# A change to a kernel

A Trainium2 kernel in Tile. Each change is traced through the code before it is run; then its result is given, and at the end why.

## The inputs

From the reference program:

~~~python
D_MODEL = 1024
BATCH = 1
SEQ = 256
DEPTH = 1
D_MIX = D_MODEL
N_MIXERS = 4
D_BRANCH = D_MIX // N_MIXERS
HEAD_DIM = 64
N_HEADS_BRANCH = D_BRANCH // HEAD_DIM
SSM_STATE = 64
SSM_GROUPS = 2
SSM_CONV = 4
SSM_CHUNK = 128
SSM_XBC = D_BRANCH + 2 * SSM_GROUPS * SSM_STATE
HGRN_CHUNK = 64
RET_CHUNK = 128
MOBA_BLOCK = 256
MOBA_TOPK = 3
MOBA_QBLOCK = 128
LN_EPS = 1e-5
RMS_EPS = 1e-6
DEEPNORM_ALPHA = (2.0 * DEPTH) ** 0.25
DEEPNORM_BETA = (8.0 * DEPTH) ** -0.25
SPLIT_SIZES = (D_BRANCH, SSM_XBC, N_HEADS_BRANCH,
               D_BRANCH, D_BRANCH, D_BRANCH, D_BRANCH,
               D_BRANCH, D_BRANCH, D_BRANCH, D_BRANCH,
               D_BRANCH, D_BRANCH, D_BRANCH, D_BRANCH)
N_IN = sum(SPLIT_SIZES)
kernel_name = "hymba_ssd_hgrn2_retnet_moba_deepnorm"
F32 = jnp.float32
_first_inputs = setup_inputs
_narrow_inputs = setup_inputs
~~~

The reference program's inputs, by name, type and shape:

~~~text
x: float32 [1, 256, 1024]
emb_ln_g: float32 [1024]
emb_ln_b: float32 [1024]
w_in: float32 [1, 1024, 3844]
ssd_conv_w: float32 [1, 4, 512]
ssd_conv_b: float32 [1, 512]
ssd_dt_bias: float32 [1, 4]
ssd_a_log: float32 [1, 4]
ssd_d: float32 [1, 4]
ssd_norm_w: float32 [1, 256]
hgrn_lb_logits: float32 [1, 256]
hgrn_norm_w: float32 [1, 256]
w_out: float32 [1, 1024, 1024]
ln_g: float32 [1, 1024]
ln_b: float32 [1, 1024]
~~~

## The kernel

This version passes the check below.

~~~python
import math
from contextlib import ExitStack
import numpy as np
import concourse.bass as bass
import concourse.tile as tile
from concourse import mybir
from concourse._compat import with_exitstack
F32 = mybir.dt.float32
F32R = mybir.dt.float32r
I32 = mybir.dt.int32
AF = mybir.ActivationFunctionType
ALU = mybir.AluOpType
AX = mybir.AxisListType
P = 128
SEQ = 256
DM = 1024
KT = DM // P
NT = SEQ // P
DB = 256
NH = 4
HD = 64
LN_EPS = 1e-5
RMS_EPS = 1e-6
ALPHA = 2.0 ** 0.25
QSCALE = HD ** -0.5
ORDER = [0, 3, 1, 2]
UNITS = [
    ("h_f", [(1028, 256)]),
    ("h_q", [(772, 256)]),
    ("h_i", [(1284, 256), (768, 4)]),
    ("m_q", [(2820, 256)]),
    ("m_k", [(3076, 256)]),
    ("xs", [(256, 256)]),
    ("bc", [(512, 256)]),
    ("zv", [(0, 256), (3332, 256)]),
    ("r_q", [(1796, 256)]),
    ("r_k", [(2052, 256)]),
    ("r_v", [(2308, 256)]),
    ("m_g", [(3588, 256)]),
    ("gg", [(1540, 256), (2564, 256)]),
]
PAIRS = ("zv", "gg")
NAMES = [n for n, _ in UNITS for _ in range(2 if n in PAIRS else 1)]
NU = len(NAMES)
UCOLS = {n: sum(c for _, c in cols) for n, cols in UNITS}
UOFF = {}
_o = 0
for _n, _ in UNITS:
    UOFF[_n] = _o
    _o += UCOLS[_n] * KT
W_FREE = _o
CHAN = ("h_f", "h_q", "xs", "bc", "m_q", "m_k", "r_q", "r_k", "m_g")
ROWS = [("dtb", 4), ("alog", 4), ("dsk", 8), ("snw", 256), ("hnw", 256),
        ("eg", 1024), ("eb", 1024), ("lg", 1024), ("lb", 1024)]
ROFF = {}
_o = 0
for _n, _c in ROWS:
    ROFF[_n] = (_o, _c)
    _o += _c
R_FREE = _o
R_SMALL = ROFF["eg"][0]
WARM = 3
OCOLS = [(0, 512, 1024), (0, 512, 768, 1024)]
C_EG, C_EB, C_CW, C_CB, C_LB = 0, 8, 16, 32, 36
C_FREE = 38
K_ID, K_TRI, K_UP, K_ONE2, K_EYE = 0, 128, 256, 384, 386
K_FREE = 450
def _consts():
    p = np.arange(P)
    k = np.zeros((P, K_FREE), np.float32)
    k[:, K_ID:K_ID + P] = np.eye(P)
    k[:, K_TRI:K_TRI + P] = p[:, None] <= p[None, :]
    k[:, K_UP:K_UP + P] = p[:, None] > p[None, :]
    k[:, K_ONE2] = p < 64
    k[:, K_ONE2 + 1] = p >= 64
    k[:, K_EYE:K_EYE + 64] = (p[:, None] % 64) == np.arange(64)[None, :]
    t = np.arange(SEQ, dtype=np.float64)
    gam = 1.0 - 2.0 ** (-5.0 - np.arange(NH))
    ret = np.zeros((P, 2, 2, SEQ), np.float32)
    for n in range(2):
        for hh in range(2):
            g = gam[2 * n + hh]
            ret[64 * hh:64 * hh + 64, 0, n, :] = g ** t
            ret[64 * hh:64 * hh + 64, 1, n, :] = QSCALE * g ** (-t)
    slopes = 2.0 ** (-8.0 * np.arange(1, NH + 1) / NH)
    ali = np.zeros((P, NH, 2, P), np.float32)
    rel = (p[:, None] - p[None, :]).astype(np.float64)
    for h in range(NH):
        ali[:, h, 0, :] = -slopes[h] * (rel + P)
        ali[:, h, 1, :] = np.where(rel >= 0, -slopes[h] * rel, -1e30)
    lev = np.zeros((P, 5, 64), np.int32)
    s = p % 64
    tt = np.arange(64)
    for i, m in enumerate((1, 2, 4, 8, 16)):
        lev[:, i, :] = ((s[:, None] // (2 * m)) == (tt[None, :] // (2 * m))) & (
            (s[:, None] // m) % 2 == 0) & ((tt[None, :] // m) % 2 == 1)
    return k, ret, ali, lev
@with_exitstack
def hybrid_layer(
    ctx: ExitStack,
    tc: tile.TileContext,
    x: bass.AP,
    w: bass.AP,
    wo: bass.AP,
    rows: bass.AP,
    chan: bass.AP,
    consts: bass.AP,
    ret_tab: bass.AP,
    ali_tab: bass.AP,
    lev_tab: bass.AP,
    out: bass.AP,
):
    nc = tc.nc
    PSUM = bass.MemoryType.PSUM
    cp = ctx.enter_context(tc.tile_pool(name="cp", bufs=1))
    wp = ctx.enter_context(tc.tile_pool(name="wp", bufs=1))
    sp = ctx.enter_context(tc.tile_pool(name="sp", bufs=1))
    pp = ctx.enter_context(tc.tile_pool(name="pp", bufs=8, space=PSUM))
    ctx.enter_context(tc.manual_schedule())
    def sb(shape, name, tag=None, dt=F32, bufs=1):
        return sp.tile(shape, dt, name=name, tag=tag or name, bufs=bufs)
    def bank(name):
        return pp.tile([P, 512], F32, tag="pp", name=name)
    def flat(t):
        return t.rearrange("p a b -> p (a b)")
    def heads(t):
        return t.rearrange("p (a d) -> p a d", d=HD)
    xt = [sb([P, DM], f"xt{T}") for T in range(NT)]
    ch = cp.tile([P, C_FREE], F32, name="ch")
    nc.scalar.dma_start(ch, chan)
    for T in range(NT):
        for c in range(0, DM, 512):
            nc.sync.dma_start(xt[T][:, c:c + 512], x[T * P:(T + 1) * P, c:c + 512])
    ck = cp.tile([P, K_FREE], F32, name="ck")
    ident = ck[:, K_ID:K_ID + P]
    tri = ck[:, K_TRI:K_TRI + P]
    one2 = ck[:, K_ONE2:K_ONE2 + 2]
    eye64 = ck[:, K_EYE:K_EYE + 64]
    mhalf = cp.tile([P, 8], F32, name="mhalf")
    nc.gpsimd.memset(mhalf, -0.5)
    nc.gpsimd.memset(ident, 1.0)
    nc.gpsimd.affine_select(out=ident, in_=ident, pattern=[[1, P]], compare_op=ALU.is_equal, fill=0.0,
                            base=0, channel_multiplier=-1)
    lnb = sb([P, 1], "lnb")
    nc.scalar.copy(lnb, mhalf[:, 0:1])
    warm = sb([P, 512], "warm", tag="att")
    nc.vector.memset(warm, 0.0)
    wb = bank("warm")
    for _ in range(WARM):
        nc.tensor.matmul(wb, warm[:, :P], warm, start=True, stop=True)
    e1 = sb([P, 2, SEQ], "e1")
    nc.gpsimd.memset(e1, 0.0)
    yh = sb([P, 8, P], "yh")
    nc.gpsimd.memset(yh, 0.0)
    names = NAMES + [f"wo{i}" for i in ORDER]
    raw, wlo, whi = {}, {}, {}
    SPENT_LO = {30: "ldec", 31: "mm", 32: "ra1", 33: "xc", 34: "xt0", 35: "xt1"}
    SPENT_HI = {36: "ra0", 37: "yh"}
    def load_w(i, j, parts=1):
        name = names[i]
        if i < NU:
            c = UCOLS[name]
            shape = [P, 2 if name in PAIRS else 4, c]
            o = UOFF[name] + (2 * (i - names.index(name)) + j) * shape[1] * c
            src = w[:, o:o + shape[1] * c].rearrange("p (k c) -> p k c", c=c)
        else:
            b = int(name[2:])
            shape = [P, 2, 512]
            src = wo[:, 2 * b:2 * b + 2, j * 512:j * 512 + 512]
        t = wp.tile(shape, F32, tag="raw", bufs=5, name=f"wr_{name}_{j}")
        st = shape[1] // parts
        for q in range(parts):
            r = slice(q * st, (q + 1) * st)
            nc.sync.dma_start(t[:, r, :], src[:, r, :])
        raw[i, j] = t
    def part_tile(i, j, kind, spent):
        shape = list(raw[i, j].shape)
        q = 2 * i + j
        if q in spent:
            return sb(shape, f"{kind}_{names[i]}_{j}", tag=spent[q], dt=F32R)
        return wp.tile(shape, F32R, tag=kind, bufs=6, name=f"{kind}_{names[i]}_{j}")
    def split_hi(i, j, parts=1, which=None, copy=nc.scalar.copy):
        t = raw[i, j]
        if (i, j) not in whi:
            whi[i, j] = part_tile(i, j, "whi", SPENT_HI)
        st = t.shape[1] // parts
        for q in which or range(parts):
            r = slice(q * st, (q + 1) * st)
            copy(whi[i, j][:, r, :], t[:, r, :])
    def split_lo(i, j, parts=1, which=None):
        t = raw[i, j]
        if (i, j) not in wlo:
            wlo[i, j] = part_tile(i, j, "wlo", SPENT_LO)
        st = t.shape[1] // parts
        for q in which or range(parts):
            r = slice(q * st, (q + 1) * st)
            nc.vector.tensor_sub(wlo[i, j][:, r, :], t[:, r, :], whi[i, j][:, r, :].bitcast(F32))
    for i in range(2):
        for j in range(2):
            load_w(i, j)
    nc.sync.dma_start(ck[:, P:], consts[:, P:])
    lev = cp.tile([P, 5, 64], I32, name="lev")
    nc.sync.dma_start(lev, lev_tab)
    rw = cp.tile([P, R_SMALL], F32, name="rw")
    nc.sync.dma_start(rw, rows[:, 0:R_SMALL].to_broadcast([P, R_SMALL]))
    for j in range(2):
        load_w(2, j)
    def row(n):
        o, c = ROFF[n]
        return rw[:, o:o + c]
    def rsqrt_of(dst, src, scale, eps):
        nc.gpsimd.tensor_scalar(dst, src, scale, eps, op0=ALU.mult, op1=ALU.add)
        nc.gpsimd.tensor_tensor(dst, dst, mhalf[:, :dst.shape[1]], op=ALU.pow)
    xn = [sb([P, DM], f"xn{T}") for T in range(NT)]
    lmv = [sb([P, 2], f"lmv{T}") for T in range(NT)]
    lrs = [sb([P, 1], f"lrs{T}") for T in range(NT)]
    lst = [sb([P, 2, 6], f"lst{T}") for T in range(NT)]
    def ln_stats(T, hf):
        nc.vector.bn_stats(lst[T][:, hf, :], xt[T][:, hf * 512:hf * 512 + 512])
    def ln_scale(T):
        nc.vector.bn_aggr(lmv[T], lst[T])
        nc.vector.tensor_scalar(lrs[T], lmv[T][:, 1:2], LN_EPS, None, op0=ALU.add)
        nc.gpsimd.tensor_tensor(lrs[T], lrs[T], mhalf[:, :1], op=ALU.pow)
    ln_stats(0, 0)
    ln_stats(0, 1)
    ln_scale(0)
    ln_stats(1, 0)
    nc.vector.scalar_tensor_tensor(lnb, lmv[0][:, 0:1], -1.0, lrs[0], op0=ALU.mult, op1=ALU.mult)
    ln_stats(1, 1)
    ln_scale(1)
    for c in range(0, DM, 512):
        nc.scalar.activation(xn[0][:, c:c + 512], xt[0][:, c:c + 512], AF.Identity,
                             scale=lrs[0][:, 0:1], bias=lnb[:, 0:1])
    for c in range(0, DM, 256):
        nc.vector.tensor_scalar(xn[1][:, c:c + 256], xt[1][:, c:c + 256], lmv[1][:, 0:1],
                                lrs[1][:, 0:1], op0=ALU.subtract, op1=ALU.mult)
    split_hi(0, 0, 2)
    hhi = cp.tile([P, KT, SEQ], F32R, name="hhi")
    hlo = cp.tile([P, KT, SEQ], F32R, name="hlo")
    trp = [bank(f"tr{j}").rearrange("p (k t) -> p k t", k=2) for j in range(5)]
    trb = [trp[(k + 1) // 2][:, (k + 1) % 2, :] for k in range(KT)]
    for T in range(NT):
        for k in range(KT):
            nc.tensor.transpose(trb[k][:, T * P:(T + 1) * P], xn[T][:, k * P:(k + 1) * P],
                                ident)
    hfs = {}
    CASTS = {1: ((1, 0), (0,)), 4: ((0, 1), (0,)), 5: ((0, 1), (1,)), 6: ((1, 1), (0,)),
             7: ((1, 1), (1,))}
    def h_in(k):
        hf = hfs[k] = sb([P, SEQ], f"hf{k}", tag="hf", bufs=6)
        g, b = ch[:, C_EG + k:C_EG + k + 1], ch[:, C_EB + k:C_EB + k + 1]
        t = trb[k]
        if k == 0:
            nc.scalar.activation(hhi[:, k, :], t, AF.Identity, scale=g, bias=b)
            nc.vector.tensor_scalar(hf, t, g, b, op0=ALU.mult, op1=ALU.add)
            return
        nc.scalar.activation(hf, t, AF.Identity, scale=g, bias=b)
        if k in CASTS:
            split_hi(*CASTS[k][0], 2, CASTS[k][1])
        nc.vector.tensor_copy(hhi[:, k, :], hf)
        if k == 3:
            split_hi(1, 0, 2, (1,), nc.vector.tensor_copy)
        h_rest(k - 1)
        if k == KT - 1:
            h_rest(k)
    def h_rest(k):
        nc.vector.tensor_sub(hlo[:, k, :], hfs[k], hhi[:, k, :].bitcast(F32))
    for k in range(KT):
        h_in(k)
    ps_of, hq = {}, {}
    def first_units():
        ps = [[bank(f"pj_{names[i]}{n}")[:, :SEQ] for n in range(2)] for i in range(2)]
        for n in range(2):
            ps_of["h_f", n], hq[n] = ps[0][n], ps[1][n]
        def part(i, k, q):
            l = (whi, whi, wlo)[q][i, k // 4][:, k % 4]
            r = (hhi, hlo, hhi)[q]
            for n in range(2):
                nc.tensor.matmul(ps[i][n], l[:, n * P:(n + 1) * P], r[:, k, :],
                                 start=(k == 0 and q == 0), stop=(k == KT - 1 and q == 2))
        for k in range(KT + 2):
            for i, d, q in ((0, 0, 0), (0, 1, 1), (1, 1, 0), (1, 2, 1)):
                if 0 <= k - d < KT:
                    part(i, k - d, q)
        for i in range(2):
            for j in range(2):
                split_lo(i, j)
            for k in range(KT):
                part(i, k, 2)
    def project(slot):
        i, j = divmod(slot, 2)
        name = names[i]
        if name in PAIRS:
            p = slot - 2 * names.index(name)
            for T in range(NT):
                if p == 0:
                    ps_of[name, T] = bank(f"pj_{name}{T}")
                for k in range(2 * p, 2 * p + 2):
                    hi, lo = whi[i, j][:, k % 2, :], wlo[i, j][:, k % 2, :]
                    ts = slice(T * P, (T + 1) * P)
                    for q, (l, r) in enumerate(((hhi, hi), (hlo, hi), (hhi, lo))):
                        nc.tensor.matmul(ps_of[name, T], l[:, k, ts], r, start=(k == 0 and q == 0),
                                         stop=(k == KT - 1 and q == 2))
            return
        def wk(k):
            hi = whi[i, k // 4][:, k % 4]
            return hi, wlo[i, k // 4][:, k % 4]
        if name in CHAN:
            if j == 0:
                ps_of[name] = pp.tile([P, 2, SEQ], F32, tag="pp", name=f"pj_{name}")
            ps = ps_of[name][:, j, :]
            cs = slice(j * P, (j + 1) * P)
            def trip(k):
                hi, lo = wk(k)
                return ((hi[:, cs], hhi[:, k, :]), (hi[:, cs], hlo[:, k, :]),
                        (lo[:, cs], hhi[:, k, :]))
        else:
            if name == "h_i":
                ps_of[name, j] = bank(f"pj_h_i{j}")
                ps = ps_of[name, j][:, :UCOLS[name]]
            else:
                if j == 0:
                    ps_of[name] = pp.tile([P, NT, DB], F32, tag="pp", name=f"pj_{name}")
                ps = ps_of[name][:, j, :]
            ts = slice(j * P, (j + 1) * P)
            def trip(k):
                hi, lo = wk(k)
                return (hhi[:, k, ts], hi), (hlo[:, k, ts], hi), (hhi[:, k, ts], lo)
        seq = [(k, q) for k in range(KT) for q in range(3)]
        if slot < 6:
            seq.sort(key=lambda kq: kq[1] == 2)
        for n, (k, q) in enumerate(seq):
            l, r = trip(k)[q]
            nc.tensor.matmul(ps, l, r, start=(n == 0), stop=(n == len(seq) - 1))
    yhi = cp.tile([P, KT, SEQ], F32R, name="yhi")
    ylo = cp.tile([P, KT, SEQ], F32R, name="ylo")
    ytb = {}
    def y_transpose(y, idx):
        b = bank(f"yt{idx}").rearrange("p (a t) -> p a t", a=2)
        for j in range(2):
            for T in range(NT):
                nc.tensor.transpose(b[:, j, T * P:(T + 1) * P], y[:, T, j * P:(j + 1) * P], ident)
        ytb[idx] = b
    def y_split(idx):
        ks = slice(2 * idx, 2 * idx + 2)
        nc.scalar.copy(yhi[:, ks, :], ytb[idx])
        nc.vector.tensor_sub(ylo[:, ks, :], ytb[idx], yhi[:, ks, :].bitcast(F32))
    def hs(t, h, lo_, n_):
        r = 64 * (h % 2)
        return t[r:r + 64, h // 2, lo_:lo_ + n_]
    def vslice(v, T, h):
        return v[:, T, h * HD:(h + 1) * HD]
    def heads_av(b, T, pieces):
        for h in range(NH):
            pc_ = pieces(h)
            for i, (l, r) in enumerate(pc_):
                for c in range(2):
                    nc.tensor.matmul(b[c * 64:c * 64 + 64, T * 4 + h, :], l[:, c * 64:c * 64 + 64], r,
                                     start=(i == 0), stop=(i == len(pc_) - 1))
    f = sb([P, 2, SEQ], "f")
    kk = sb([P, 2, SEQ], "kk")
    A = sb([P, 2 * SEQ], "A")
    qk = sb([P, 2, SEQ], "qk", tag="s2a")
    B = flat(kk)
    Fm = {1: flat(f)}
    att = sb([P, 8, 64], "att", tag="att")
    hb = {}
    lbt = sb([P, 4], "lbt")
    lg = ch[:, C_LB:C_LB + 2]
    def lower_bound():
        nc.vector.tensor_sub(lbt[:, 0:2], lg, lg)
        nc.vector.tensor_scalar(lbt[:, 2:4], lbt[:, 0:2], -1.0, 1.0, op0=ALU.mult, op1=ALU.add)
    def hgrn_gate(n):
        sg = sb([P, SEQ], f"sg{n}", tag="sg")
        nc.scalar.activation(sg, ps_of["h_f", n], AF.Sigmoid)
        nc.scalar.activation(f[:, n, :], sg, AF.Identity, scale=lbt[:, 2 + n:3 + n],
                             bias=lbt[:, n:n + 1])
    def hgrn_key():
        nc.vector.tensor_scalar(flat(kk), flat(f), -1.0, 1.0, op0=ALU.mult, op1=ALU.add)
    def hgrn_query():
        for n in range(2):
            nc.vector.tensor_mul(qk[:, n, :], hq[n], kk[:, n, :])
        for n in range(2):
            nc.vector.tensor_mul(A[:, n * SEQ:(n + 1) * SEQ], hq[n], f[:, n, :])
        nc.vector.tensor_mul(flat(e1)[:, 0::2], A[:, 1::2], B[:, 0::2])
    def hgrn_diag(t, o0):
        if o0 == 0:
            hb["pc"] = bank("pc")
        pc = hb["pc"]
        for T in range(NT):
            for n in range(2):
                o = o0 + T * 4 + n * 2
                for c in range(2):
                    s_ = T * P + c * 64
                    nc.tensor.matmul(pc[c * 64:c * 64 + 64, o:o + 2], t[:, n, s_:s_ + 64], one2,
                                     start=True, stop=True)
    def par4(t):
        return t.rearrange("p (b a) t -> p b a t", b=2)
    def hgrn_diag_in():
        pc = hb["pc"]
        sh = [P, 2, 4, 64]
        nc.vector.tensor_mul(par4(att), eye64.unsqueeze(1).unsqueeze(1).to_broadcast(sh),
                             pc[:, 0:8].rearrange("p (a b) -> p b a", b=2).unsqueeze(3)
                             .to_broadcast(sh))
        nc.vector.copy_predicated(par4(att), lev[:, 0, :].unsqueeze(1).unsqueeze(1).to_broadcast(sh),
                                  pc[:, 8:16].rearrange("p (a b) -> p b a", b=2).unsqueeze(3)
                                  .to_broadcast(sh))
    def hix(T, h):
        return (h % 2) * 4 + T * 2 + h // 2
    def widen(m):
        nb = 2 * SEQ // (2 * m)
        Fv = Fm[m].rearrange("p (b two) -> p b two", two=2)
        Av = A.rearrange("p (b two m) -> p b two m", two=2, m=m)
        Bv = B.rearrange("p (b two m) -> p b two m", two=2, m=m)
        nc.vector.tensor_mul(Av[:, :, 1, :], Av[:, :, 1, :], Fv[:, :, 0:1].to_broadcast([P, nb, m]))
        nc.vector.tensor_mul(Bv[:, :, 0, :], Bv[:, :, 0, :], Fv[:, :, 1:2].to_broadcast([P, nb, m]))
        if m < 64:
            Fn = sb([P, nb], f"F{2 * m}")
            nc.vector.tensor_mul(Fn, Fv[:, :, 0], Fv[:, :, 1])
            Fm[2 * m] = Fn
    def ab(t, h, lo_, n_):
        r = 64 * (h % 2)
        o = (h // 2) * SEQ + lo_
        return t[r:r + 64, o:o + n_]
    def level(m):
        bs = [bank(f"lv{m}{par}") for par in range(2)]
        for T in range(NT):
            for n in range(2):
                for c in range(2):
                    for par in range(2):
                        o = T * P + c * 64
                        q = (T * 2 + n) * 64
                        h = 2 * n + par
                        nc.tensor.matmul(bs[par][c * 64:c * 64 + 64, q:q + 64],
                                         ab(B, h, o, 64), ab(A, h, o, 64), start=True, stop=True)
        hb[m] = bs
    def level_in(m):
        i = (1, 2, 4, 8, 16).index(m)
        for par in range(2):
            nc.vector.copy_predicated(att[:, par * 4:par * 4 + 4, :],
                                      lev[:, i, :].unsqueeze(1).to_broadcast([P, 4, 64]),
                                      heads(hb[m][par][:, 0:256]))
    def level32():
        hb[32] = [heads(bank(f"lv32{par}")) for par in range(2)]
        for T in range(NT):
            for n in range(2):
                for c in range(2):
                    for par in range(2):
                        o = T * P + c * 64
                        h = 2 * n + par
                        nc.tensor.matmul(hb[32][par][c * 64:c * 64 + 32, T * 2 + n, 32:64],
                                         ab(B, h, o, 32), ab(A, h, o + 32, 32), start=True, stop=True)
    def level32_in():
        for c in range(2):
            nc.scalar.copy(yh[c * 64:c * 64 + 64, :, c * 64:c * 64 + 64], att[c * 64:c * 64 + 64])
        for par in range(2):
            for c in range(2):
                nc.scalar.copy(yh[c * 64:c * 64 + 32, par * 4:par * 4 + 4, c * 64 + 32:c * 64 + 64],
                               hb[32][par][c * 64:c * 64 + 32, 0:4, 32:64])
    def level64():
        hb[64] = [bank(f"lv64{par}") for par in range(2)]
        for T in range(NT):
            for n in range(2):
                for par in range(2):
                    q = (T * 2 + n) * 64
                    h = 2 * n + par
                    nc.tensor.matmul(hb[64][par][par * 64:par * 64 + 64, q:q + 64], ab(B, h, T * P, 64),
                                     ab(A, h, T * P + 64, 64), start=True, stop=True)
    def level64_in():
        for par in range(2):
            nc.scalar.copy(yh[0:64, par * 4:par * 4 + 4, 64:128], heads(hb[64][par][par * 64:par * 64 + 64, 0:256]))
    l128 = sb([P, 4, P], "l128")
    def level128():
        hb[128] = [bank(f"lv128{par}") for par in range(2)]
        for n in range(2):
            for par in range(2):
                nc.tensor.matmul(hb[128][par][:, n * P:(n + 1) * P], ab(B, 2 * n + par, 0, P),
                                 ab(A, 2 * n + par, P, P), start=True, stop=True)
    def level128_in():
        for par in range(2):
            nc.scalar.copy(l128[:, par * 2:par * 2 + 2, :],
                           hb[128][par][:, 0:256].rearrange("p (a t) -> p a t", t=P))
    hv = sb([P, NT, DB], "hv", tag="hv")
    ho = sb([P, 8, HD], "ho")
    hrs = sb([P, 8], "hrs")
    def hgrn_av(T):
        if T == 0:
            hb["o"] = heads(bank("hgo"))
        heads_av(hb["o"], T, lambda h: [(yh[:, hix(T, h), :], vslice(hv, T, h))]
                 + ([(l128[:, (h % 2) * 2 + h // 2, :], vslice(hv, 0, h))] if T else []))
    def hgrn_norm():
        nc.scalar.copy(ho, hb["o"])
        sq = sb([P, 8, HD], "hsq", tag="sq")
        nc.scalar.activation(sq, hb["o"], AF.Square)
        ss = sb([P, 8], "hss")
        nc.vector.tensor_reduce(ss, sq, axis=AX.X, op=ALU.add)
        rsqrt_of(hrs, ss, 1.0 / HD, RMS_EPS)
    def hgrn_scale():
        nc.vector.tensor_mul(ho, ho, hrs.unsqueeze(2).to_broadcast([P, 8, HD]))
        ho2 = ho.rearrange("p (t h) d -> p t (h d)", t=NT)
        nc.vector.tensor_mul(ho2, ho2, row("hnw").unsqueeze(1).to_broadcast([P, NT, DB]))
    gg = sb([P, NT, 2, DB], "gg", tag="yh")
    def gates():
        for T in range(NT):
            nc.scalar.activation(gg[:, T], ps_of["gg", T].rearrange("p (a c) -> p a c", a=2), AF.Silu)
    def gated(y, n):
        y2 = y.rearrange("p (t h) d -> p t (h d)", t=NT)
        nc.vector.tensor_mul(y2, y2, gg[:, :, n, :])
    def h_values():
        for T in range(NT):
            nc.scalar.copy(hv[:, T, :], ps_of["h_i", T][:, :DB])
            nc.vector.tensor_add(u[:, T * 4:T * 4 + 4], ps_of["h_i", T][:, DB:DB + 4], row("dtb"))
    xc = sb([P, 4, SEQ], "xc")
    acc = {}
    def conv(n, name):
        ps = ps_of[name][:, n % 2, :]
        if n % 2 == 0:
            acc[name] = sb([P, 2, SEQ], f"cacc_{name}", tag="cacc", bufs=2)
        a_ = acc[name][:, n % 2, :]
        def tap(i):
            return ch[:, C_CW + 4 * i + n:C_CW + 4 * i + n + 1]
        nc.scalar.activation(a_, ps, AF.Identity, scale=tap(3), bias=ch[:, C_CB + n:C_CB + n + 1])
        for d in range(1, 4):
            nc.vector.scalar_tensor_tensor(a_[:, d:], ps[:, :SEQ - d], tap(3 - d), a_[:, d:],
                                           op0=ALU.mult, op1=ALU.add)
    def conv_silu(name, n0):
        nc.scalar.activation(xc[:, n0:n0 + 2, :], acc[name], AF.Silu)
    zs = sb([P, NT, DB], "zs")
    u = sb([P, 8], "u")
    def z_in(T):
        nc.scalar.activation(zs[:, T, :], ps_of["zv", T][:, :DB], AF.Silu)
    dt = sb([P, 8], "dt")
    a = sb([P, 2, 4], "a")
    upr = cp.tile([P, P], F32R, name="upr")
    ali = sb([P, NH, SEQ], "ali", tag="ra1")
    ra = [sb([P, 8, P], f"ra{i}", dt=F32R) for i in range(2)]
    nc.gpsimd.tensor_copy(upr, ck[:, K_UP:K_UP + P])
    sd = {}
    def ssd_step_a():
        au = sb([P, 8], "au")
        sd["ex"] = sb([P, 8], "ex")
        sd["ea"] = sb([P, 4], "ea")
        nc.vector.scalar_tensor_tensor(au, u, -1.0, u, op0=ALU.mult, op1=ALU.max)
        nc.scalar.activation(sd["ea"], row("alog"), AF.Exp)
        nc.scalar.activation(sd["ex"], au, AF.Exp, scale=-1.0)
    def ssd_step_b():
        ex = sd["ex"]
        zz = sb([P, 8], "zz")
        z2 = sb([P, 8], "z2")
        po_ = sb([P, 8], "po_")
        nc.vector.tensor_scalar(zz, ex, 2.0, None, op0=ALU.add)
        nc.vector.reciprocal(zz, zz)
        nc.vector.tensor_mul(zz, zz, ex)
        nc.vector.tensor_mul(z2, zz, zz)
        nc.vector.tensor_scalar(po_, z2, 1.0 / 17, None, op0=ALU.mult)
        for j in range(7, 0, -1):
            nc.vector.scalar_tensor_tensor(po_, po_, 1.0 / (2 * j + 1), z2, op0=ALU.add, op1=ALU.mult)
        nc.vector.scalar_tensor_tensor(po_, po_, 1.0, zz, op0=ALU.add, op1=ALU.mult)
        nc.vector.tensor_scalar(dt, u, 0.0, None, op0=ALU.max)
        nc.vector.scalar_tensor_tensor(dt, po_, 2.0, dt, op0=ALU.mult, op1=ALU.add)
        nc.vector.scalar_tensor_tensor(a, dt.rearrange("p (t h) -> p t h", t=2), -1.0,
                                       sd["ea"].unsqueeze(1).to_broadcast([P, 2, 4]),
                                       op0=ALU.mult, op1=ALU.mult)
        a8 = flat(a)
        ahi = sb([P, 8], "ahi", dt=F32R)
        alo = sb([P, 8], "alo", dt=F32R)
        nc.vector.tensor_copy(ahi, a8)
        nc.vector.tensor_sub(alo, a8, ahi.bitcast(F32))
        for t, src in ((ra[0], ahi), (ra[1], alo)):
            nc.gpsimd.affine_select(out=t, in_=src.bitcast(F32).unsqueeze(2).to_broadcast([P, 8, P]),
                                    pattern=[[0, 8], [1, P]], compare_op=ALU.is_ge, fill=0.0,
                                    base=0, channel_multiplier=-1)
    ldec = sb([P, 8, P], "ldec")
    mm = sb([P, 8, P], "mm")
    mk = sb([P, 2, SEQ], "mk", tag="s2a")
    sm = sb([P, 2, 2, P], "sm", tag="s2a")
    scx = sb([P, 2, P], "scx")
    ecum = sb([P, 4], "ecum")
    xdt = sb([P, 8, HD], "xdt")
    xsd = sb([P, 8, HD], "xsd")
    xde = sb([P, 4, HD], "xde")
    sy = sb([P, 8, HD], "sy")
    syf = flat(sy)
    def ssd_seg():
        sd["seg"] = []
        for T in range(NT):
            b = bank(f"seg{T}").rearrange("p (a t) -> p a t", t=P)
            for i in range(2):
                nc.tensor.matmul(b, upr, ra[i][:, T * 4:T * 4 + 4, :], start=(i == 0), stop=(i == 1))
            sd["seg"].append(b)
        sd["ec"] = bank("ecum")
        nc.tensor.matmul(sd["ec"][:, 0:4], tri, a[:, 1, :], start=True, stop=True)
    def ssd_exp():
        for T in range(NT):
            nc.scalar.activation(ldec[:, T * 4:T * 4 + 4, :], sd["seg"][T], AF.Exp)
        nc.scalar.activation(ecum, sd["ec"][:, 0:4], AF.Exp)
    def ssd_scores():
        sd["sc"] = [bank(f"scg{g}").rearrange("p (a t) -> p a t", t=P) for g in range(2)]
        for j, (s_, t_) in enumerate(((0, 0), (1, 1), (0, 1))):
            for g in range(2):
                r = slice(g * 64, g * 64 + 64)
                nc.tensor.matmul(sd["sc"][g][:, j, :], xc[r, 2, s_ * P:(s_ + 1) * P],
                                 xc[r, 3, t_ * P:(t_ + 1) * P], start=True, stop=True)
    def ssd_scores_in():
        for g in range(2):
            nc.vector.tensor_mul(sm[:, :, g, :], sd["sc"][g][:, 0:2, :],
                                 tri.unsqueeze(1).to_broadcast([P, 2, P]))
            nc.scalar.copy(scx[:, g, :], sd["sc"][g][:, 2, :])
    def ssd_mask():
        nc.vector.tensor_mul(mm.rearrange("p (a b) t -> p a b t", b=2),
                             ldec.rearrange("p (a b) t -> p a b t", b=2),
                             sm.rearrange("p a b t -> p (a b) t").unsqueeze(2)
                             .to_broadcast([P, 4, 2, P]))
    def ssd_xt():
        b = bank("xst")
        for T in range(NT):
            for n in range(2):
                nc.tensor.transpose(b[:, T * DB + n * P:T * DB + (n + 1) * P],
                                    xc[:, n, T * P:(T + 1) * P], ident)
        sd["xt"] = heads(b)
    def ssd_xt_in():
        sh = [P, 8, HD]
        nc.vector.tensor_mul(xdt, sd["xt"], dt.unsqueeze(2).to_broadcast(sh))
        nc.vector.tensor_mul(xsd, sd["xt"], row("dsk").unsqueeze(2).to_broadcast(sh))
        nc.vector.tensor_mul(xde, xdt[:, 0:4, :], ldec[:, 0:4, P - 1:P].to_broadcast([P, 4, HD]))
    def ssd_av():
        sd["y"] = heads(bank("ssy"))
        for i in range(8):
            for c in range(2):
                nc.tensor.matmul(sd["y"][c * 64:c * 64 + 64, i, :], mm[:, i, c * 64:c * 64 + 64],
                                 xdt[:, i, :], start=True, stop=True)
        sd["o"] = bank("sso")
        for g in range(2):
            nc.tensor.matmul(sd["o"][:, g * P:(g + 1) * P], scx[:, g, :],
                             flat(xde)[:, g * P:(g + 1) * P], start=True, stop=True)
    def ssd_gate():
        yo = sb([P, 4, HD], "syo", tag="sg")
        nc.vector.tensor_add(sy, sd["y"], xsd)
        nc.vector.tensor_mul(yo, heads(sd["o"][:, :DB]), ecum.unsqueeze(2).to_broadcast([P, 4, HD]))
        nc.vector.tensor_add(sy[:, 4:8, :], sy[:, 4:8, :], yo)
        nc.vector.tensor_mul(syf, syf, flat(zs))
        sd["sq"] = sb([P, 4, P], "ssq", tag="sq")
        nc.scalar.activation(flat(sd["sq"]), syf, AF.Square)
    def ssd_norm():
        ss = sb([P, 4], "sss")
        nc.vector.tensor_reduce(ss, sd["sq"], axis=AX.X, op=ALU.add)
        sd["rs"] = sb([P, 4], "srs")
        rsqrt_of(sd["rs"], ss, 1.0 / P, RMS_EPS)
    def ssd_out():
        snw = row("snw")
        for T in range(NT):
            for g in range(2):
                i = T * 2 + g
                nc.vector.scalar_tensor_tensor(syf[:, i * P:(i + 1) * P], syf[:, i * P:(i + 1) * P],
                                               sd["rs"][:, i:i + 1], snw[:, g * P:(g + 1) * P],
                                               op0=ALU.mult, op1=ALU.mult)
    mq = sb([P, 2, SEQ], "mq", tag="f")
    mv = sb([P, NT, DB], "mv", tag="kk")
    pe = sb([P, 3 * NH, P], "pe", tag="xt0")
    mpt = sb([P, 3 * NH, P], "mpt", tag="xt1")
    mmax = sb([P, 8], "mmax")
    msum = sb([P, 8], "msum")
    mo = sb([P, 2, SEQ], "mo", tag="e1")
    pe0 = pe[:, 0:4, :]
    pe1 = pe[:, 4:12, :].rearrange("p (h a) t -> p h (a t)", a=2)
    md = {}
    def moba_load():
        nc.sync.dma_start(ali, ali_tab)
    def moba_q():
        nc.scalar.mul(mq, ps_of["m_q"], QSCALE)
    def moba_k():
        nc.scalar.copy(mk, ps_of["m_k"])
    def moba_v():
        for T in range(NT):
            nc.scalar.copy(mv[:, T, :], ps_of["zv", T][:, DB:])
    def moba_scores(T):
        n_ = P * (T + 1)
        md[T] = [bank(f"ms{T}{par}").rearrange("p (a t) -> p a t", a=2) for par in range(2)]
        for n in range(2):
            for par in range(2):
                h = 2 * n + par
                nc.tensor.matmul(md[T][par][:, n, :n_], hs(mq, h, T * P, P), hs(mk, h, 0, n_),
                                 start=True, stop=True)
    def moba_max(T, hh):
        n_ = P * (T + 1)
        pt = (pe0, pe1)[T]
        for h in hh:
            i = T * 4 + h
            nc.vector.tensor_tensor_reduce(pt[:, h, :], md[T][h % 2][:, h // 2, :n_],
                                           ali[:, h, SEQ - n_:], 1.0, -3e38,
                                           op0=ALU.add, op1=ALU.max, accum_out=mmax[:, i:i + 1])
        i = T * 4 + hh[0]
        nc.vector.tensor_scalar(mmax[:, i:i + len(hh)], mmax[:, i:i + len(hh)], -1.0, None,
                                op0=ALU.mult)
    def moba_exp(T, hh):
        pt = (pe0, pe1)[T]
        for h in hh:
            i = T * 4 + h
            nc.scalar.activation(pt[:, h, :], pt[:, h, :], AF.Exp, bias=mmax[:, i:i + 1],
                                 accum_out=msum[:, i:i + 1])
    def moba_tr(j):
        b = bank(f"mpt{j}").rearrange("p (a t) -> p a t", t=P)
        for i in range(4):
            nc.tensor.transpose(b[:, i, :], pe[:, j * 4 + i, :], ident)
        md["t", j] = b
    def moba_tr_in(j):
        nc.scalar.copy(mpt[:, j * 4:j * 4 + 4, :], md["t", j])
    def moba_scale(T):
        nc.vector.reciprocal(msum[:, 4 * T:4 * T + 4], msum[:, 4 * T:4 * T + 4])
        pt = (pe0, pe1)[T]
        for h in range(NH):
            i = T * 4 + h
            nc.vector.tensor_scalar(pt[:, h, :], pt[:, h, :], msum[:, i:i + 1], None, op0=ALU.mult)
    def moba_av():
        md["o"] = pp.tile([P, 2, SEQ], F32, tag="pp", name="mbo")
        for n in range(2):
            for T in range(NT):
                for i in range(T + 1):
                    for par in range(2):
                        h = 2 * n + par
                        nc.tensor.matmul(md["o"][par * 64:par * 64 + 64, n, T * P:(T + 1) * P],
                                         vslice(mv, i, h),
                                         mpt[:, h if T == 0 else 4 + 2 * h + i, :],
                                         start=(i == 0), stop=(i == T))
    def moba_out():
        g = sb([P, 2, SEQ], "g_m_g", tag="xdt")
        nc.scalar.activation(g, ps_of["m_g"], AF.Silu)
        nc.vector.tensor_mul(mo, md["o"], g)
        nc.scalar.copy(yhi[:, 6:8, :], mo)
        nc.vector.tensor_sub(ylo[:, 6:8, :], mo, yhi[:, 6:8, :].bitcast(F32))
    ret = sb([P, 2, 2, SEQ], "ret", tag="xt0")
    rq = sb([P, 2, SEQ], "rq", tag="A")
    rk = sb([P, 2, SEQ], "rk", tag="att")
    rv = sb([P, NT, DB], "rv", tag="hv")
    rat = sb([P, 2, 6, P], "rat", tag="ra0")
    ro = sb([P, 8, HD], "ro", tag="l128")
    rrs = sb([P, 8], "rrs")
    rd = {}
    def ret_load():
        nc.sync.dma_start(ret, ret_tab)
    def ret_q():
        nc.vector.tensor_mul(rq, ps_of["r_q"], ret[:, 0])
    def ret_k():
        nc.vector.tensor_mul(rk, ps_of["r_k"], ret[:, 1])
    def ret_v():
        nc.scalar.copy(rv, ps_of["r_v"])
    def ret_scores():
        rd["s"] = [bank(f"rs{par}").rearrange("p (a t) -> p a t", t=P) for par in range(2)]
        for T in range(NT):
            for n in range(2):
                for par in range(2):
                    h = 2 * n + par
                    nc.tensor.matmul(rd["s"][par][:, T * 2 + n, :], hs(rk, h, T * P, P),
                                     hs(rq, h, T * P, P), start=True, stop=True)
    def ret_cross():
        rd["x"] = [bank(f"rx{par}").rearrange("p (a t) -> p a t", t=P) for par in range(2)]
        for n in range(2):
            for par in range(2):
                h = 2 * n + par
                nc.tensor.matmul(rd["x"][par][:, n, :], hs(rk, h, 0, P), hs(rq, h, P, P),
                                 start=True, stop=True)
    def ret_scores_in():
        for par in range(2):
            nc.vector.tensor_mul(rat[:, par, 0:4], rd["s"][par],
                                 tri.unsqueeze(1).to_broadcast([P, NH, P]))
    def ret_cross_in():
        for par in range(2):
            nc.scalar.copy(rat[:, par, 4:6], rd["x"][par][:, 0:2])
    def ret_av(T):
        if T == 0:
            rd["o"] = heads(bank("reo"))
        heads_av(rd["o"], T, lambda h: [(rat[:, h % 2, T * 2 + h // 2, :], vslice(rv, T, h))]
                 + ([(rat[:, h % 2, 4 + h // 2, :], vslice(rv, 0, h))] if T else []))
    def ret_norm():
        st = sb([P, 8, 6], "rst")
        m_ = sb([P, 8, 2], "rmv")
        for i in range(8):
            nc.vector.bn_stats(st[:, i, :], rd["o"][:, i, :])
        for i in range(8):
            nc.vector.bn_aggr(m_[:, i, :], st[:, i, :])
        nc.vector.tensor_sub(ro, rd["o"], m_[:, :, 0:1].to_broadcast([P, 8, HD]))
        rsqrt_of(rrs, m_[:, :, 1], 1.0, LN_EPS)
    def ret_scale():
        nc.vector.tensor_mul(ro, ro, rrs.unsqueeze(2).to_broadcast([P, 8, HD]))
    rowt = {}
    def load_rows(first):
        t = cp.tile([P, 2, DM], F32, tag="rb", name=f"rb{first}")
        o = R_SMALL + first * DM
        nc.sync.dma_start(t, rows[:, o:o + 2 * DM].to_broadcast([P, 2 * DM]))
        rowt[first] = t
    def residual(T):
        rb = rowt[0]
        nc.vector.scalar_tensor_tensor(xn[T], xn[T], ALPHA, rb[:, 0, :], op0=ALU.mult, op1=ALU.mult)
        nc.vector.scalar_tensor_tensor(xn[T], rb[:, 1, :], ALPHA, xn[T], op0=ALU.mult, op1=ALU.add)
    po = {}
    def oproj(i, T, c0, c1):
        if i == 0:
            po[T, c0] = bank(f"po{T}_{c0}")[:, :c1 - c0]
        ts = slice(T * P, (T + 1) * P)
        hf, cs = c0 // 512, slice(c0 % 512, c0 % 512 + c1 - c0)
        for j in range(2):
            k = 2 * ORDER[i] + j
            hi, lo = whi[NU + i, hf][:, j, cs], wlo[NU + i, hf][:, j, cs]
            nc.tensor.matmul(po[T, c0], yhi[:, k, ts], hi, start=(i == 0 and j == 0), stop=False)
            nc.tensor.matmul(po[T, c0], yhi[:, k, ts], lo, start=False, stop=False)
            nc.tensor.matmul(po[T, c0], ylo[:, k, ts], hi, start=False, stop=(i == 3 and j == 1))
    fst = [sb([P, len(OCOLS[T]) - 1, 6], f"fst{T}") for T in range(NT)]
    def out_add(T, n):
        cs = slice(OCOLS[T][n], OCOLS[T][n + 1])
        nc.vector.tensor_add(xn[T][:, cs], xn[T][:, cs], po[T, cs.start])
        nc.vector.bn_stats(fst[T][:, n, :], xn[T][:, cs])
    def out_norm(T):
        rb = rowt[2]
        m_ = sb([P, 2], f"fmv{T}")
        nc.vector.bn_aggr(m_, fst[T])
        rs = sb([P, 1], f"frs{T}")
        rsqrt_of(rs, m_[:, 1:2], 1.0, LN_EPS)
        cuts = [slice(a, b) for a, b in zip(OCOLS[T], OCOLS[T][1:])]
        for cs in (slice(0, 512), slice(512, 1024)):
            nc.vector.scalar_tensor_tensor(xn[T][:, cs], xn[T][:, cs], m_[:, 0:1], rb[:, 0, cs],
                                           op0=ALU.subtract, op1=ALU.mult)
        for cs in cuts:
            nc.vector.scalar_tensor_tensor(xn[T][:, cs], xn[T][:, cs], rs[:, 0:1], rb[:, 1, cs],
                                           op0=ALU.mult, op1=ALU.add)
            nc.sync.dma_start(out[T * P:(T + 1) * P, cs], xn[T][:, cs])
    steps = {
        0: [lambda: hgrn_gate(0), lambda: hgrn_gate(1)],
        1: [hgrn_key],
        4: [hgrn_query, lambda: widen(1)],
        6: [moba_load],
        7: [lambda: hgrn_diag(qk, 0), lambda: hgrn_diag(e1, 8), lambda: level(2), h_values,
            hgrn_diag_in],
        8: [lambda: level_in(2), lambda: widen(2), moba_q],
        9: [lambda: level(4), lambda: widen(4)],
        10: [lambda: level_in(4), lambda: level(8), moba_k],
        11: [lambda: level_in(8), lambda: widen(8)],
        12: [lambda: level(16), lambda: moba_scores(0), lambda: conv(0, "xs")],
        13: [lambda: moba_max(0, (0, 1, 2, 3)), lambda: moba_exp(0, (0, 1, 2, 3)), ssd_step_a,
             lambda: level_in(16), lambda: widen(16), lambda: conv(1, "xs")],
        14: [level32, lambda: moba_scores(1), lambda: conv(2, "bc"), level32_in],
        15: [lambda: moba_max(1, (0, 1)), lambda: moba_max(1, (2, 3)), lambda: moba_exp(1, (0, 1, 2, 3)),
             lambda: widen(32), lambda: conv(3, "bc"), lambda: moba_scale(0)],
        16: [level64, lambda: widen(64), lambda: conv_silu("xs", 0), lambda: conv_silu("bc", 2),
             level64_in, lambda: moba_scale(1)],
        17: [lambda: load_rows(0), ssd_step_b],
        18: [level128, ssd_scores, lambda: moba_tr(0), lambda: moba_tr(1), moba_v, level128_in,
             lambda: z_in(0), lambda: z_in(1), ssd_scores_in, lambda: moba_tr_in(0), lambda: moba_tr_in(1)],
        20: [ssd_xt, ssd_seg, ssd_exp, lambda: moba_tr(2), lambda: hgrn_av(0), lambda: hgrn_av(1),
             lambda: moba_tr_in(2), ret_load],
        21: [ret_q, ssd_xt_in, ssd_mask, hgrn_norm, lambda: residual(0)],
        22: [moba_av, ssd_av, ret_k, lambda: residual(1), lambda: load_rows(2)],
        23: [ssd_gate, ssd_norm],
        24: [ret_v, ret_scores, ret_cross, ssd_out, ret_scores_in, ret_cross_in],
        25: [hgrn_scale],
        26: [lambda: y_transpose(sy.rearrange("p (t h) d -> p t (h d)", t=2), 0),
             lambda: ret_av(0), lambda: ret_av(1), lambda: y_split(0), moba_out],
        27: [ret_norm],
        28: [ret_scale],
        30: [gates, lambda: gated(ho, 0)],
        31: [lambda: gated(ro, 1)],
        32: [lambda: y_transpose(ho.rearrange("p (t h) d -> p t (h d)", t=2), 1),
             lambda: y_transpose(ro.rearrange("p (t h) d -> p t (h d)", t=2), 2),
             lambda: y_split(1), lambda: y_split(2)],
    }
    s0 = 2 * NU
    def begin(slot):
        if slot < 32:
            load_w(*divmod(slot + 6, 2))
        if slot == 0:
            for j in range(2):
                split_hi(2, j)
            for j in range(2):
                split_lo(2, j)
        elif 1 < slot < 34:
            split_hi(*divmod(slot + 4, 2))
        for st in steps.get(slot, []):
            st()
        if 1 < slot < 34:
            split_lo(*divmod(slot + 4, 2))
    first_units()
    lower_bound()
    for slot in range(s0):
        begin(slot)
        if slot > 3:
            project(slot)
    order = [(i, T, n) for i, T in ((0, 0), (1, 0), (0, 1), (2, 0), (3, 0))
             for n in range(len(OCOLS[T]) - 1)]
    order += [(i, 1, n) for n in range(len(OCOLS[1]) - 1) for i in range(1, 4)]
    for n, (i, T, c) in enumerate(order):
        if n % 2 == 0 and n < 16:
            begin(s0 + n // 2)
        oproj(i, T, *OCOLS[T][c:c + 2])
        if i == 3:
            out_add(T, c)
            if c == len(OCOLS[T]) - 2:
                out_norm(T)
def kernel(x, emb_ln_g, emb_ln_b, w_in, ssd_conv_w, ssd_conv_b, ssd_dt_bias, ssd_a_log,
           ssd_d, ssd_norm_w, hgrn_lb_logits, hgrn_norm_w, w_out, ln_g, ln_b):
    import concourse.bacc as _bacc
    import concourse.tile as _tile
    from concourse import mybir as _mybir
    from concourse.bass_utils import run_bass_kernel_spmd as _run
    f = np.float32
    w3 = np.asarray(w_in, f)[0].reshape(KT, P, -1).transpose(1, 0, 2)
    w_pack = np.concatenate(
        [np.concatenate([w3[:, :, o:o + c] for o, c in cols], axis=2).reshape(P, -1)
         for _, cols in UNITS], axis=1)
    wo_pack = np.asarray(w_out, f)[0].reshape(KT, P, DM).transpose(1, 0, 2)
    dsk = np.asarray(ssd_d, f)[0]
    row_pack = np.concatenate([
        np.asarray(ssd_dt_bias, f)[0], np.asarray(ssd_a_log, f)[0], dsk, dsk,
        np.asarray(ssd_norm_w, f)[0], np.asarray(hgrn_norm_w, f)[0],
        np.asarray(emb_ln_g, f), np.asarray(emb_ln_b, f),
        np.asarray(ln_g, f)[0], np.asarray(ln_b, f)[0]])[None]
    chan_pack = np.concatenate([
        np.asarray(emb_ln_g, f).reshape(KT, P).T, np.asarray(emb_ln_b, f).reshape(KT, P).T,
        np.asarray(ssd_conv_w, f)[0].reshape(4, 4, P).transpose(2, 0, 1).reshape(P, 16),
        np.asarray(ssd_conv_b, f)[0].reshape(4, P).T,
        np.asarray(hgrn_lb_logits, f)[0].reshape(2, P).T], axis=1)
    k, ret, ali, lev = _consts()
    ins = {"x": np.asarray(x, f)[0], "w": w_pack, "wo": wo_pack, "rows": row_pack,
           "chan": chan_pack, "consts": k, "ret": ret, "ali": ali.reshape(P, NH, SEQ), "lev": lev}
    nc = _bacc.Bacc("TRN2", target_bir_lowering=False, num_devices=1)
    arrays, args = {}, []
    for name, a in ins.items():
        a = np.ascontiguousarray(a)
        arrays[f"in_{name}_dram"] = a
        args.append(nc.dram_tensor(f"in_{name}_dram", a.shape, _mybir.dt.from_np(a.dtype),
                                   kind="ExternalInput").ap())
    args.append(nc.dram_tensor("out_0_dram", (SEQ, DM), _mybir.dt.from_np(np.dtype("float32")),
                               kind="ExternalOutput").ap())
    with _tile.TileContext(nc) as tc:
        hybrid_layer(tc, *args)
    r = _run(nc, [arrays], core_ids=[0])
    return r.results[0]["out_0_dram"].reshape(1, SEQ, DM)
~~~

## The check

Each version is built for the chip and then run in the instruction-level simulator with its race detector on. The run must end, and the outputs must be finite and agree with the reference within bounds. A version can fail by a data race, a semaphore race, a deadlock, NaN or inf, wrong values, a read of memory that it has not written, or a refusal by the build. The simulator fills memory that was never written with NaN and refuses most reads of bytes that still belong to an earlier tile. Tile gives a tile its slot at its first write; tiles of one tag take their slots in the order in which the code first writes them, while other ready work may be reordered; a deadlock over slots is found when the kernel is built.

## Change 1, to the kernel above

~~~diff
--- before.py
+++ after.py
@@ -128,9 +128,9 @@
     xt = [sb([P, DM], f"xt{T}") for T in range(NT)]
     ch = cp.tile([P, C_FREE], F32, name="ch")
     nc.scalar.dma_start(ch, chan)
-    for T in range(NT):
-        for c in range(0, DM, 512):
-            nc.sync.dma_start(xt[T][:, c:c + 512], x[T * P:(T + 1) * P, c:c + 512])
+    for T, st in ((0, 512), (1, DM)):
+        for c in range(0, DM, st):
+            nc.sync.dma_start(xt[T][:, c:c + st], x[T * P:(T + 1) * P, c:c + st])
     ck = cp.tile([P, K_FREE], F32, name="ck")
     ident = ck[:, K_ID:K_ID + P]
     tri = ck[:, K_TRI:K_TRI + P]
@@ -146,8 +146,10 @@
     warm = sb([P, 512], "warm", tag="att")
     nc.vector.memset(warm, 0.0)
     wb = bank("warm")
-    for _ in range(WARM):
-        nc.tensor.matmul(wb, warm[:, :P], warm, start=True, stop=True)
+    def keep_warm(n):
+        for _ in range(n):
+            nc.tensor.matmul(wb, warm[:, :P], warm, start=True, stop=True)
+    keep_warm(WARM)
     e1 = sb([P, 2, SEQ], "e1")
     nc.gpsimd.memset(e1, 0.0)
     yh = sb([P, 8, P], "yh")
@@ -167,7 +169,8 @@
             b = int(name[2:])
             shape = [P, 2, 512]
             src = wo[:, 2 * b:2 * b + 2, j * 512:j * 512 + 512]
-        t = wp.tile(shape, F32, tag="raw", bufs=5, name=f"wr_{name}_{j}")
+        t = (sb(shape, f"wr_{name}_{j}", tag=("mm", "ldec")[j]) if i == 0 else
+             wp.tile(shape, F32, tag="raw", bufs=5, name=f"wr_{name}_{j}"))
         st = shape[1] // parts
         for q in range(parts):
             r = slice(q * st, (q + 1) * st)
@@ -195,16 +198,16 @@
         for q in which or range(parts):
             r = slice(q * st, (q + 1) * st)
             nc.vector.tensor_sub(wlo[i, j][:, r, :], t[:, r, :], whi[i, j][:, r, :].bitcast(F32))
-    for i in range(2):
-        for j in range(2):
+    for j in range(2):
+        for i in range(2):
             load_w(i, j)
+    for j in range(2):
+        load_w(2, j)
     nc.sync.dma_start(ck[:, P:], consts[:, P:])
     lev = cp.tile([P, 5, 64], I32, name="lev")
     nc.sync.dma_start(lev, lev_tab)
     rw = cp.tile([P, R_SMALL], F32, name="rw")
     nc.sync.dma_start(rw, rows[:, 0:R_SMALL].to_broadcast([P, R_SMALL]))
-    for j in range(2):
-        load_w(2, j)
     def row(n):
         o, c = ROFF[n]
         return rw[:, o:o + c]
@@ -239,10 +242,13 @@
     hlo = cp.tile([P, KT, SEQ], F32R, name="hlo")
     trp = [bank(f"tr{j}").rearrange("p (k t) -> p k t", k=2) for j in range(5)]
     trb = [trp[(k + 1) // 2][:, (k + 1) % 2, :] for k in range(KT)]
-    for T in range(NT):
-        for k in range(KT):
-            nc.tensor.transpose(trb[k][:, T * P:(T + 1) * P], xn[T][:, k * P:(k + 1) * P],
-                                ident)
+    def h_transpose(k, T):
+        nc.tensor.transpose(trb[k][:, T * P:(T + 1) * P], xn[T][:, k * P:(k + 1) * P], ident)
+    for k in range(KT):
+        h_transpose(k, 0)
+    keep_warm(1)
+    for k in range(6):
+        h_transpose(k, 1)
     hfs = {}
     CASTS = {1: ((1, 0), (0,)), 4: ((0, 1), (0,)), 5: ((0, 1), (1,)), 6: ((1, 1), (0,)),
              7: ((1, 1), (1,))}
@@ -282,6 +288,9 @@
             for i, d, q in ((0, 0, 0), (0, 1, 1), (1, 1, 0), (1, 2, 1)):
                 if 0 <= k - d < KT:
                     part(i, k - d, q)
+            if k == 0:
+                h_transpose(6, 1)
+                h_transpose(7, 1)
         for i in range(2):
             for j in range(2):
                 split_lo(i, j)
@@ -815,14 +824,15 @@
         nc.vector.bn_aggr(m_, fst[T])
         rs = sb([P, 1], f"frs{T}")
         rsqrt_of(rs, m_[:, 1:2], 1.0, LN_EPS)
-        cuts = [slice(a, b) for a, b in zip(OCOLS[T], OCOLS[T][1:])]
         for cs in (slice(0, 512), slice(512, 1024)):
             nc.vector.scalar_tensor_tensor(xn[T][:, cs], xn[T][:, cs], m_[:, 0:1], rb[:, 0, cs],
                                            op0=ALU.subtract, op1=ALU.mult)
-        for cs in cuts:
+        st = (512, 256)[T]
+        for n, c in enumerate(range(0, DM, st)):
+            cs = slice(c, c + st)
             nc.vector.scalar_tensor_tensor(xn[T][:, cs], xn[T][:, cs], rs[:, 0:1], rb[:, 1, cs],
                                            op0=ALU.mult, op1=ALU.add)
-            nc.sync.dma_start(out[T * P:(T + 1) * P, cs], xn[T][:, cs])
+            (nc.sync, nc.scalar)[n % 2].dma_start(out[T * P:(T + 1) * P, cs], xn[T][:, cs])
     steps = {
         0: [lambda: hgrn_gate(0), lambda: hgrn_gate(1)],
         1: [hgrn_key],
~~~

### Trace

1. The diff hunk by hunk.
 - Input load: `xt[1]` comes in one DMA of 1024 columns, and `xt[0]` stays in two of 512.
 - Warm-up: the loop becomes `keep_warm(n)`, writing bank `wb` and reading `warm` (tag "att").
 - `load_w`: for i == 0 the raw tile moves from tag "raw" to "mm" (j=0) or "ldec" (j=1) in `sp`.
 - Load order: (0,0), (1,0), (0,1), (1,1), (2,0), (2,1), now ahead of `ck`, `lev` and `rw`.
 - Transposes: all eight k for T=0, one warm matmul, then k = 0..5 for T=1.
 - `first_units`: at k == 0 it adds `h_transpose(6, 1)` and `h_transpose(7, 1)`.
 - `out_norm`: pieces are 512 wide for T=0 and 256 for T=1, with stores alternating between sync and scalar.

2. Input load. T=0: c = 0, 512. T=1: c = 0 only, columns 0..1023. Both cover what `ln_stats(T, 0)` and `ln_stats(T, 1)` read. `xt[1][:, hf * 512:...]` now depends on one DMA instead of two, and Tile sets that wait. Closed.

3. Does the late `keep_warm(1)` touch anything given away? `warm` has tag "att", and the next tile of that tag, `att`, is first written in `hgrn_diag_in` at slot 7, long after. `wb` holds one of eight "pp" slots. Before `first_units` the bank tiles are warm and tr0..tr4, six in all. The late matmul needs no new slot. Its start flag clears bits only in the bank of `wb`, which no transpose uses.

4. Raw tiles under "mm" and "ldec". Unit 0 is h_f with 256 columns, so the shape is [P, 4, 256], 4096 bytes per partition. `mm` and `ldec` are [P, 8, P] F32, also 4096 bytes, so the slots do not grow. Writers of tag "mm" in order: wr_h_f_0, then `mm` in `ssd_mask` (slot 21), then the wlo tile of q = 31. For "ldec": wr_h_f_1, `ssd_exp` (slot 20), q = 30. The last readers of the h_f raws are the `split_lo(0, j)` calls in `first_units`, before slot 20. The slots are free in time.

5. The "raw" ring with 5 buffers. Loads before the loop: (1,0), (1,1), (2,0), (2,1), four slots. Slot 0 loads (3,0), the fifth. Slot 1 loads (3,1) and needs (1,0), whose last reader is `split_lo(1, 0)` in `first_units`, earlier in the code. Slot 2 loads (4,0) and needs (1,1), likewise done. Slot 3 needs (2,0), read last by `split_lo(2, 0)` in `begin(0)`. No cycle appears.

6. Moved constants. `ck[:, P:]` supplies tri, one2, eye64 and K_UP. `ident` is columns 0..127 and is made by gpsimd. The first readers of the loaded part, `upr` and later the diagonals, stand after the DMA in the code. The delay only costs time.

7. Transposes. The map `trb[k] = trp[(k + 1) // 2][:, (k + 1) % 2, :]` gives: k=0 in tr0 half 1, k=5 in tr3 half 0, k=6 in tr3 half 1, k=7 in tr4 half 0. Each `trb[k]` is [P, 256]: columns 0..127 from T=0, columns 128..255 from T=1. After the top-level loops, k = 0..5 have both halves. k = 6 and 7 have only columns 0..127.

8. Who reads `trb[6]` and `trb[7]`, and where in the code? The loop `for k in range(KT): h_in(k)` comes at top level, before `first_units()` is called. `h_in(6)` sets `t = trb[k]` and runs `nc.scalar.activation(hf, t, AF.Identity, scale=g, bias=b)` over all 256 columns. `h_in(7)` does the same. The transposes that write columns 128..255 are traced only inside `first_units`, after `part(0, 0, 0)`.

9. Could Tile put the transpose before the read? Dependencies come from the access history as instructions are traced. When `h_in(6)` is traced, nothing has written those columns. The later transpose is recorded as a write after a read, so it must wait for the activation. `ctx.enter_context(tc.manual_schedule())` is also in force. The order is therefore fixed the wrong way on every schedule.

10. Did some earlier tile leave finite data there? tr3 and tr4 are among the first six tiles of an eight-slot pool, and only `wb` precedes the tr tiles. Their slots have no previous tenant, and their second-half columns were never written by any matmul. The simulator holds NaN in them. The activation puts those bytes into `hf`, then `hhi[:, 6, 128:]`, then every projection through `part(i, 6, q)`.

11. Bank slots for a deadlock: pj_h_f0 and pj_h_f1 can take the two unused slots, and the pj_h_q pair at k == 1 can take warm and tr0. The late transposes need tr3 and tr4, still held by their own tiles. They wait on ACT's `h_in(6)` and `h_in(7)`, which wait on nothing later on PE. No hang.

12. `out_norm`. T=0: c = 0, 512. T=1: c = 0, 256, 512, 768. Each is covered by the earlier subtract on the 512-wide halves. `fst[T]` still follows `OCOLS`. Stores from scalar are HWDGE, legal for a plain copy, and the pieces are disjoint.

13. Weighing. The only fault found is that of steps 8 to 10: certain, early, and independent of schedule. The activation for k = 6 should read PSUM columns that nothing has written. NaN in the output would be the consequence, but the unwritten read comes first.

Verdict before the run: it reads memory that it has not written, or goes out of bounds (chance of passing: 3 in 100).

### Result

The version read memory that it had not written, or went out of bounds.

~~~text
RuntimeError: Attempt to read data for psum tensor tr3_143 (id: 5) accessed memory that's partially uninitialized
~~~

## Trying a fix

Step 8 found this fault, with steps 9 and 10: `tr3_143` is `tr3`, read by `h_in(6)`, and "partially uninitialized" fits its missing columns 128..255. `h_in(7)` on `tr4` has the same slip. Both reads must follow the late transposes; moving them keeps the early `part(0, 0, 0)`.

~~~diff
--- before.py
+++ after.py
@@ -272,5 +272,5 @@
     def h_rest(k):
         nc.vector.tensor_sub(hlo[:, k, :], hfs[k], hhi[:, k, :].bitcast(F32))
-    for k in range(KT):
+    for k in range(6):
         h_in(k)
     ps_of, hq = {}, {}
@@ -292,4 +292,6 @@
                 h_transpose(6, 1)
                 h_transpose(7, 1)
+                h_in(6)
+                h_in(7)
         for i in range(2):
             for j in range(2):
~~~

Both halves of `trb[6]` and `trb[7]` are now written before their reads. `hlo[:, 5, :]`, `hhi[:, 6, :]` and `whi[1, 1]` are still produced before their first matmuls, at k = 6, 6 and 5. PE waits on `h_in(5)` before writing `tr3`, and nothing there waits on the new transposes. The `pj_h_q` banks at k = 1 can take the slots of `warm` and `tr0`. A hidden second fault is the remaining risk. Chance of passing: 89 in 100.

The patched version passed the check.

The pass confirms that the reads now follow the late transposes; the patched version was not run on a chip. The patch cures the fault for k = 6 and k = 7 and keeps the change whole. It gives up only the place of `h_in(6)` and `h_in(7)`, now traced behind `part(0, 0, 0)`. The raw-tile, load-order and store hunks ran only together, so none is proven alone.

## Why change 1 failed

The rule that decides the case is that a writer traced after a reader cannot feed it. It follows from the order of the code, and the runs bear it out. Before the change, all sixteen transposes stood at top level ahead of the loop over `h_in`, so each of its 256-column reads found both halves written.

A chip would be expected to give wrong values (not run): the Trainium skill's PSUM page says that nothing resets PSUM data within a process, so half the tokens of k = 6 and 7 would come from 0.0 or stale data and enter every projection.

The trace in hindsight. The forecast was right, and its cause is the real one. Steps 8 and 9 decided it, and both hold. In step 2 the count of two DMAs holds only for `xt[1]` as a whole: each 512-column half that `ln_stats` reads came in one DMA before the change as well. In step 10 `part(i, 6, q)` serves only h_f and h_q; the other units read `hhi` in `project`. Neither slip touches the verdict. Recounted: `(6 + 1) // 2` is 3 with half 1, so `trb[6]` does lie in tr3; six of eight banks are taken before `first_units`; the h_f raw tile and `mm` are both 4096 bytes per partition. Moving h_f to tags "mm" and "ldec", the DMA order and the split stores are all kept by the patched version. Its pass agrees with steps 4, 5, 6 and 12, though it tests those hunks only together.

To carry over. When some iterations of a producer loop are moved into a later function, check that the consumer loop's matching iterations stand behind them, counting every column the consumer reads.
